# A change to a kernel

A Trainium2 kernel in Tile for eight cores. Each change is traced through the code before it is run; then its result is given, and at the end why.

## The inputs

From the reference program:

~~~python
D_MODEL = 2048
BATCH = 1
SEQ = 256
DEPTH = 1
MIX_W = D_MODEL // 2
DIFF_HEADS = 8
DIFF_HEAD_DIM = MIX_W // DIFF_HEADS // 2
DIFF_V_DIM = 2 * DIFF_HEAD_DIM
CONV_CH = MIX_W
CONV_WIDTH = 31
RET_HEADS = 8
RET_HEAD_DIM = MIX_W // RET_HEADS
N_BRANCH = 3
XATTN_HEADS = 4
XATTN_HEAD_DIM = D_MODEL // XATTN_HEADS
MEM_TOKENS = 256
FFN_HIDDEN = -(-8 * D_MODEL // (3 * 256)) * 256
ROPE_THETA = 10000.0
Q_BLOCK = 128
RET_CHUNK = 128
EPS = 1e-6
NEG_INF = -1e30
IN_SPLITS = [MIX_W, MIX_W, MIX_W,
             2 * CONV_CH,
             MIX_W, MIX_W, MIX_W, MIX_W,
             N_BRANCH * D_MODEL]
IN_COLS = sum(IN_SPLITS)
kernel_name = "hybrid_diffattn_conformer_retention_block"
_drawn_inputs = setup_float32
def setup_float32(seed: int = 0) -> dict:
    key = jax.random.key(0)
    ks = jax.random.split(key, 24)
    f32 = jnp.float32
    def nrm(k, shape, fan_in):
        return jax.random.normal(k, shape, f32) * fan_in ** -0.5
    def gain(k, shape):
        return 1.0 + 0.02 * jax.random.normal(k, shape, f32)
    return {
        "x": jax.random.normal(ks[0], (BATCH, SEQ, D_MODEL), f32),
        "mem": jax.random.normal(ks[1], (BATCH, MEM_TOKENS, D_MODEL), f32),
        "norm_mix": gain(ks[2], (DEPTH, D_MODEL)),
        "w_in": nrm(ks[3], (DEPTH, D_MODEL, IN_COLS), D_MODEL),
        "diff_lambda": 0.1 * jax.random.normal(ks[4], (DEPTH, 4, DIFF_HEAD_DIM), f32),
        "diff_subln": gain(ks[5], (DEPTH, DIFF_V_DIM)),
        "conv_w": nrm(ks[6], (DEPTH, CONV_WIDTH, CONV_CH), CONV_WIDTH),
        "conv_b": 0.02 * jax.random.normal(ks[7], (DEPTH, CONV_CH), f32),
        "conv_ln_g": gain(ks[8], (DEPTH, CONV_CH)),
        "conv_ln_b": 0.02 * jax.random.normal(ks[9], (DEPTH, CONV_CH), f32),
        "ret_gn_g": gain(ks[10], (DEPTH, MIX_W)),
        "w_branch": nrm(ks[11], (DEPTH, N_BRANCH, MIX_W, D_MODEL), MIX_W),
        "w_out": nrm(ks[12], (DEPTH, D_MODEL, D_MODEL), D_MODEL),
        "norm_xattn": gain(ks[13], (DEPTH, D_MODEL)),
        "norm_mem": gain(ks[14], (DEPTH, D_MODEL)),
        "xattn_wq": nrm(ks[15], (DEPTH, D_MODEL, D_MODEL), D_MODEL),
        "xattn_wkv": nrm(ks[16], (DEPTH, D_MODEL, 2 * D_MODEL), D_MODEL),
        "xattn_wo": nrm(ks[17], (DEPTH, D_MODEL, D_MODEL), D_MODEL),
        "norm_ffn": gain(ks[18], (DEPTH, D_MODEL)),
        "ffn_w13": nrm(ks[19], (DEPTH, D_MODEL, 2 * FFN_HIDDEN), D_MODEL),
        "ffn_w2": nrm(ks[20], (DEPTH, FFN_HIDDEN, D_MODEL), FFN_HIDDEN),
        "norm_final": gain(ks[21], (D_MODEL,)),
    }
def setup_float32(seed=0):
    import zlib
    import numpy as np
    out = dict(_drawn_inputs(seed))
    spreads = {}
    factors = {'norm_mix': 2.689,
     'diff_lambda': 8.0,
     'diff_subln': 5.912,
     'conv_b': 4.267,
     'conv_ln_g': 8.0,
     'conv_ln_b': 8.0,
     'ret_gn_g': 8.0,
     'norm_xattn': 8.0,
     'norm_mem': 8.0,
     'norm_ffn': 12.021,
     'norm_final': 7.615}
    for name, (base, spread) in spreads.items():
        noise = np.random.default_rng([zlib.crc32(name.encode()), seed]).standard_normal(out[name].shape)
        drawn = base * np.exp(spread * noise) if base else spread * noise
        out[name] = __import__('jax').numpy.asarray(drawn.astype(out[name].dtype))
    for name, factor in factors.items():
        out[name] = (out[name] * factor).astype(out[name].dtype)
    return out
def setup_inputs():
    return {k: jnp.asarray(v).astype(jnp.bfloat16) for k, v in setup_float32(0).items()}
~~~

## The kernel

This version passes the check below. Parts that the changes do not touch are left out, as marked.

~~~python
import math
import numpy as np
import ml_dtypes
import concourse.bass as bass
import concourse.tile as tile
from concourse import mybir
from concourse.replica_groups import get_cc_xor_peer_info
BF = mybir.dt.bfloat16
HF = mybir.dt.float16
F32 = mybir.dt.float32
ALU = mybir.AluOpType
ACTF = mybir.ActivationFunctionType
AX = mybir.AxisListType
GROUPS = [list(range(8))]
CORES = ("core_a", "core_b", "hbm")
EPS = 1e-6
HID = 704
def input_shard_spec():
    return {
        "x": (None, None, CORES),
        "mem": (None, None, CORES),
        "norm_mem": (None, CORES),
# ... lines 23 to 35 left out
def _tables():
    def bf(a):
        return np.asarray(a, np.float32).astype(ml_dtypes.bfloat16)
    ident = np.eye(128, dtype=np.float32)
    def rot(half, blocks):
        p = np.zeros((128, 128), np.float32)
        size = 2 * half
        for b in range(blocks):
            for i in range(half):
                p[b * size + i + half, b * size + i] = -1.0
                p[b * size + i, b * size + i + half] = 1.0
        return p
    mask = np.where(np.arange(128)[None, :] <= np.arange(128)[:, None], 0.0, -1e30)
    t = np.arange(256, dtype=np.float32)
    dinv = (10000.0 ** (-np.arange(0, 64, 2, dtype=np.float32) / 64)).astype(np.float32)
    rinv = (1.0 / (10000.0 ** np.linspace(0.0, 1.0, 64, dtype=np.float32))).astype(np.float32)
    dang = (t[:, None] * dinv[None, :]).astype(np.float32).T
    rang = (t[:, None] * rinv[None, :]).astype(np.float32).T
# ... lines 54 to 58 left out
    trig = np.concatenate([cosd, sind, cosr, sinr], 1).astype(np.float16)
    lg = np.log1p(-np.exp2(-5.0 - np.arange(8, dtype=np.float64)))
    i = np.arange(128)[None, :]
    j = np.arange(128)[:, None]
# ... lines 63 to 68 left out
def kernel(tc, ins, outs):
# ... lines 70 to 79 left out
    own_sp, pair_sp = pid % 2, pid // 2
    own_pe, peer_pe = pid_pe % 2, (pid_pe + 1) % 2
    own_dve = pid_dve % 2
    x = ins["x"]
    mem = ins["mem"]
    w_in = ins["w_in"]
    OFF = {'wca': 0, 'wcb': 4096, 'wrq': 8192, 'wrk': 12288, 'wtk': 16384, 'wdq': 28672, 'wdk': 32768, 'wg0': 36864, 'wg1': 45056, 'wg2': 53248, 'w13': 0, 'aa0': 45056, 'wkv': 61440, 'wo': 45056, 'gfin': 69632, 'aT0': 73728, 'aT1': 75264, 'wb': 77824, 'aa1': 77824, 'xr': 114944, 'rbs': 124160, 'ms': 139520, 'mn': 140544, 'mpay': 141568, 'sjunk': 142592, 'sjunk2': 143104, 'xpay': 123136, 'mr': 90112, 'x1a0': 98304, 'x1a1': 102528, 'diag': 98560, 'oa0': 106752, 'oa1': 110848, 'xT': 106752, 'o0': 106752, 'o1': 110848, 'wq': 114944, 'wout': 131328, 'w2': 114944, 'both0': 137472, 'cabS': 143616, 'cabR': 144640, 'rqkS': 145664, 'rqkR': 146688, 'dqkS': 147712, 'dqkR': 148736, 'tkS': 149760, 'tkR': 162304, 'both1': 138496, 'yall': 139520, 'x2a0': 139520, 'x2a1': 143744, 'mga0': 151808, 'mga1': 156032, 'cst': 151808, 'csta': 153856, 'fa0': 151808, 'fa1': 156032, 'tabs': 160256, 'packed': 164352, 'x10': 164352, 'x11': 165376, 'mgd0': 166400, 'rgs': 167168, 'yc': 168192, 'u': 169216, 'rq_o': 169792, 'rk_o': 170304, 'dq_o': 170816, 'dk_o': 171328, 'x20': 167168, 'x21': 168192, 'x2h0': 169216, 'x2h1': 169728, 'x2l0': 170240, 'x2l1': 170752, 'oT0': 171264, 'x1p0': 57344, 'x1p1': 57888, 'x2p0': 58432, 'x2p1': 58976, 'fp0': 59520, 'fp1': 60064, 'fact0': 90112, 'fth00': 98560, 'fth01': 99968, 'fact1': 94336, 'fth10': 101376, 'fth11': 102784, 'cmu': 155904, 'kh': 160256, 'vh': 162304, 'wsrc': 151808}
    from contextlib import ExitStack
    with ExitStack() as st:
        P_ = st.enter_context(tc.tile_pool(name="main", bufs=1))
        BIG = st.enter_context(tc.tile_pool(name="big", bufs=1))
        class P:
            @staticmethod
            def tile(shape, dtype, name):
                if name in OFF:
                    return BIG.tile(shape, dtype, name=name, offset=OFF[name])
                return P_.tile(shape, dtype, name=name)
        st.enter_context(tc.manual_schedule(engines={mybir.EngineType.PE, mybir.EngineType.Pool, mybir.EngineType.DVE, mybir.EngineType.Activation}))
        WK = st.enter_context(tc.tile_pool(name="wk", bufs=2))
        nhalf = P.tile([128, 4], F32, name="nhalf")
        nc.gpsimd.memset(nhalf[:], -0.5)
        def rsq(dst, src):
            nc.gpsimd.tensor_tensor(dst, src, nhalf[0:src.shape[0], 0:src.shape[1]], op=ALU.pow)
        PS = st.enter_context(tc.tile_pool(name="ps", bufs=1, space=bass.MemoryType.PSUM))
        def psA(shape, name, dtype=F32):
            return PS.tile(shape, dtype, name=name, tag="A", bufs=4)
        def psB(shape, name, dtype=F32):
            return PS.tile(shape, dtype, name=name, tag="B", bufs=2)
        def psC(shape, name, dtype=F32):
            return PS.tile(shape, dtype, name=name, tag="C", bufs=2)
        loads = []
        depth = [3]
        def load(dst, src, hold=None):
            d = nc.sync.dma_start(out=dst, in_=src)
            if hold is not None:
                tc.add_manual_dep(
# ... lines 116 to 119 left out
            if len(loads) >= depth[0]:
                tc.add_manual_dep(
# ... lines 122 to 124 left out
                )
            loads.append(d)
            return d
        ident = P.tile([128, 128], BF, name="ident")
        nc.scalar.dma_start(out=ident[:], in_=ident_d[:, :])
        xs = P.tile([128, 2, 256], BF, name="xs")
        nc.sync.dma_start(out=xs[:], in_=x[0, :, :].rearrange("(t p) c -> p t c", p=128))
        ms = P.tile([128, 2, 256], BF, name="ms")
        nc.sync.dma_start(out=ms[:], in_=mem[0, :, :].rearrange("(t p) c -> p t c", p=128))
        gv = P.tile([18, 128], BF, name="gv")
        nc.scalar.dma_start(out=gv[0:16, :], in_=ins["norm_mix"][0, :].rearrange("(k p) -> k p", p=128))
        nc.scalar.dma_start(out=gv[16:18, :], in_=ins["norm_mem"][0, :].rearrange("(k p) -> k p", p=128))
        def halfload(dst, col0, hold=None):
            load(dst, w_in[0, bass.ds(own_sp * 1024, 1024), bass.ds(pair_sp * 256 + col0, 256)].rearrange("(k p) c -> p k c", p=128), hold)
        wca = P.tile([128, 8, 256], BF, name="wca"); halfload(wca[:], 3072)
        wg = {}
        def gload(b):
            w_ = P.tile([128, 16, 256], BF, name=f"wg{b}")
            for hh in range(2):
                row = own_sp * 1024 if hh == 0 else (1 - own_sp) * 1024
                load(w_[:, hh * 8:hh * 8 + 8, :],
                     w_in[0, bass.ds(row, 1024), bass.ds(pid * 256 + 9216 + b * 2048, 256)].rearrange("(k p) c -> p k c", p=128))
            wg[b] = w_
        class Exchange:
            def __init__(self, outs, stream):
                self.ctx = tc.collective(replica_groups=GROUPS, shared_outs=outs, sems=len(outs), stream=stream)
                self.cc = self.ctx.__enter__()
            def gather(self, i, dst, src):
                inc = self.cc.remote_dma_broadcast_einops(dst, src, remote_sem=self.cc.sems[i], repeat="R p f -> S p R f")
                self.cc.wait_inc(self.cc.sems[i], inc, acquire=[dst])
            def swap(self, i, dst):
                for arm in tc.SwitchCoreId([mybir.EngineType.Pool], n=128):
                    par = arm.logical % 2
                    peer = get_cc_xor_peer_info(arm.logical, 1)
                    self.cc.remote_dma(dst[:, par], dst[:, par], remote_sem=self.cc.sems[i], pid=peer.peer_pid,
                                       routing_id=peer.peer_routing_id, dma_engine_mask=peer.peer_dma_mask)
                    self.cc.wait_inc(self.cc.sems[i], bin(peer.peer_dma_mask).count("1"), acquire=[dst[:, 1 - par]])
            def pair(self, i, dst, mine):
                for arm in tc.SwitchCoreId([mybir.EngineType.Pool], n=128):
                    peer = get_cc_xor_peer_info(arm.logical, 1)
                    self.cc.remote_dma(dst, mine, remote_sem=self.cc.sems[i], pid=peer.peer_pid,
                                       routing_id=peer.peer_routing_id, dma_engine_mask=peer.peer_dma_mask)
                    self.cc.wait_inc(self.cc.sems[i], bin(peer.peer_dma_mask).count("1"), acquire=[dst])
            def close(self):
                self.ctx.__exit__(None, None, None)
        ident16 = P.tile([128, 128], HF, name="ident16")
        identf = P.tile([128, 128], F32, name="identf")
        wsrc = P.tile([128, 256], HF, name="wsrc")
        nc.vector.memset(wsrc[:], 0.0)
        def warm(n, name, src=None):
            src = dec if src is None else src
            p = psC([128, 256], name)
            for i in range(n):
                nc.tensor.matmul(p[:], lhsT=src[:, 0:128], rhs=src[:], start=True, stop=True)
        sts = [P.tile([128, 2], F32, name=f"st{i}") for i in range(2)]
        sta = [P.tile([128, 8, 2], F32, name=f"sta{i}") for i in range(2)]
        xr = P.tile([128, 8, 2, 256], BF, name="xr")
        mr = P.tile([128, 8, 2, 256], HF, name="mr")
        x0 = Exchange([sta[0][:], xr[:], sta[1][:]], "g")
        nc.gpsimd.tensor_copy(identf[:], ident[:])
        warm(14, "warm0", wsrc)
        gcol = P.tile([128, 18], F32, name="gcol")
        def columns(src, name, dtype, idn):
            p = psA([128, 2, 256], f"{name}_tp", dtype)
            for t in range(2):
                for c in range(2):
                    nc.tensor.transpose(p[:, c, t * 128:(t + 1) * 128], src[:, t, c * 128:(c + 1) * 128], idn[:])
            return p
        def gained(p, g0, name, dtype):
            pay = P.tile([128, 2, 256], dtype, name=f"{name}pay")
            for c in range(2):
                d = nc.vector.tensor_scalar(pay[:, c, :], p[:, c, :], gcol[:, g0 + c:g0 + c + 1], None, op0=ALU.mult)
            return pay, d
        sjunk = P.tile([128, 256], BF, name="sjunk")
        sjunk2 = P.tile([128, 256], BF, name="sjunk2")
        def squares_act(src, i, t):
            nc.scalar.activation(sjunk[:], src[:, t, :], ACTF.Square, scale=2048 ** -0.5, accum_out=sts[i][:, t:t + 1])
        def rstd(i):
            r = P.tile([128, 2], F32, name=f"rstd{i}")
            nc.vector.tensor_reduce(r[:], sta[i][:].rearrange("p r f -> p f r"), axis=AX.X, op=ALU.add)
            nc.vector.tensor_scalar(r[:], r[:], EPS, None, op0=ALU.add)
            rsq(r[:], r[:])
            return r
        def spread(r, name):
            p = psB([128, 256], name)
            for t in range(2):
                nc.tensor.matmul(p[:, t * 128:(t + 1) * 128], lhsT=r[:, t:t + 1].broadcast_to([128, 128]), rhs=identf[:], start=True, stop=True)
            return p
        squares_act(xs, 0, 0)
        nc.vector.scalar_tensor_tensor(sjunk2[:], in0=xs[:, 1, :], scalar=1.0 / 2048, in1=xs[:, 1, :], op0=ALU.mult, op1=ALU.mult, accum_out=sts[0][:, 1:2])
        x0.gather(0, sta[0][:], sts[0][:])
        px_ = columns(xs, "x", BF, ident)
        xpay = P.tile([128, 2, 256], BF, name="xpay")
        xpay_done = nc.vector.tensor_copy(xpay[:], px_[:])
        x0.gather(1, xr[:].rearrange("p r a b -> p r (a b)"), xpay[:].rearrange("p a b -> p (a b)"))
        squares_act(ms, 1, 0)
        squares_act(ms, 1, 1)
        x0.gather(2, sta[1][:], sts[1][:])
        pt = psC([128, 18], "pt_g", BF)
        nc.tensor.transpose(pt[:], gv[:], ident[0:18, 0:18])
        nc.vector.tensor_copy(gcol[:, 0:8], pt[:, bass.ds(own_dve * 8, 8)])
        nc.vector.tensor_copy(gcol[:, 8:16], pt[:, bass.ds((1 - own_dve) * 8, 8)])
        nc.vector.tensor_copy(gcol[:, 16:18], pt[:, 16:18])
        xres = P.tile([128, 2, 256], F32, name="xres")
        nc.scalar.copy(xres[:], px_[:])
        warm(16, "warm1", wsrc)
        rx = rstd(0)
        rbx = spread(rx, "rbx")
        rbs = P.tile([128, 256], F32, name="rbs")
        nc.scalar.copy(rbs[:], rbx[:])
        xT = P.tile([128, 16, 256], HF, name="xT")
        def scale_x(hh, ks):
            for k in ks:
                row = own_dve * 8 if hh == 0 else (1 - own_dve) * 8
                nc.vector.scalar_tensor_tensor(xT[:, hh * 8 + k, :], in0=xr[:].rearrange("p r a b -> p (r a) b")[:, bass.ds(row + k, 1), :].rearrange("p o b -> p (o b)"),
                                               scalar=gcol[:, hh * 8 + k:hh * 8 + k + 1], in1=rbs[:], op0=ALU.mult, op1=ALU.mult)
        scale_x(0, range(8))
        nc.gpsimd.tensor_copy(ident16[:], ident[:])
        x0.close()
        wcb = P.tile([128, 8, 256], BF, name="wcb"); halfload(wcb[:], 4096, xpay_done)
        depth[0] = 2
        wrq = P.tile([128, 8, 256], BF, name="wrq"); halfload(wrq[:], 5120)
        sv = P.tile([32, 128], BF, name="sv")
        nc.sync.dma_start(out=sv[0:31, :], in_=ins["conv_w"][0, :, :])
        nc.sync.dma_start(out=sv[31:32, :], in_=ins["conv_b"][:, :])
        packed = P.tile([128, 384], BF, name="packed")
        nc.sync.dma_start(out=packed[:], in_=packed_d[:, :])
        rotd, rotr, mask = packed[:, 0:128], packed[:, 128:256], packed[:, 256:384]
        wrk = P.tile([128, 8, 256], BF, name="wrk"); halfload(wrk[:], 6144)
        wtk = P.tile([128, 8, 3, 256], BF, name="wtk")
        for i, col in enumerate((7168, 8192, 2048)):
            halfload(wtk[:, :, i, :], col)
        tabs = P.tile([128, 4, 256], HF, name="tabs")
        nc.sync.dma_start(out=tabs[:].rearrange("p a b -> p (a b)"), in_=trig_d[:, :])
        dec = P.tile([128, 256], HF, name="dec")
        nc.sync.dma_start(out=dec[:], in_=dec_d[bass.ds(pid * 128, 128), :])
        dl = P.tile([128, 4, 64], BF, name="dl")
        nc.sync.dma_start(
# ... lines 263 to 265 left out
        sw = P.tile([8, 128], BF, name="sw")
        for r0, src in enumerate(("conv_ln_g", "conv_ln_b", "ret_gn_g", "diff_subln")):
            nc.sync.dma_start(out=sw[r0:r0 + 1, :], in_=ins[src][:, :])
        nc.sync.dma_start(out=sw[4:6, :], in_=ins["norm_xattn"][0, :].rearrange("(k p) -> k p", p=128))
        nc.sync.dma_start(out=sw[6:8, :], in_=ins["norm_ffn"][0, :].rearrange("(k p) -> k p", p=128))
        depth[0] = 2
        wdq = P.tile([128, 8, 256], BF, name="wdq"); halfload(wdq[:], 0)
        wdk = P.tile([128, 8, 256], BF, name="wdk"); halfload(wdk[:], 1024)
        for b in (2, 0, 1):
            gload(b)
        def kparts(dst, src, pieces=2):
            ks = 16 // pieces
            return [(dst[:, hh * ks:(hh + 1) * ks, :],
                     src[hh * ks * 128:(hh + 1) * ks * 128, :].rearrange("(k p) c -> p k c", p=128)) for hh in range(pieces)]
        def kload(dst, src, pieces=2):
            for a in kparts(dst, src, pieces):
                load(*a)
        wb = P.tile([128, 3, 8, 256], BF, name="wb")
        for b in (2, 0, 1):
            load(wb[:, b], ins["w_branch"][0, b, :, :].rearrange("(k p) c -> p k c", p=128))
        wkv = P.tile([128, 16, 512], BF, name="wkv")
        def kvload(s_):
            for hh in range(2):
                load(wkv[:, hh * 8:hh * 8 + 8, s_ * 256:(s_ + 1) * 256],
                     ins["xattn_wkv"][0, hh * 1024:(hh + 1) * 1024, bass.ds(pid * 256 + s_ * 2048, 256)].rearrange("(k p) c -> p k c", p=128))
        depth[0] = 2
        kvload(0)
        wout = P.tile([128, 16, 256], BF, name="wout"); kload(wout[:], ins["w_out"][0, :, :])
        kvload(1)
        wq = P.tile([128, 16, 512], BF, name="wq"); kload(wq[:], ins["xattn_wq"][0, :, :], 4)
        def xk(k):
            return xT[:, k, :]
        def half_mm(w_, who, name):
            p = psA([128, 256], name)
            for k in range(8):
                nc.tensor.matmul(p[:], lhsT=w_[:, k, bass.ds(who * 128, 128)], rhs=xk(k), start=k == 0, stop=k == 7)
            return p
        def half_pair(ws, who, name):
            ps = [psA([128, 256], f"{name}{c}") for c in range(len(ws))]
            for k in range(8):
                for p, w_ in zip(ps, ws):
                    nc.tensor.matmul(p[:], lhsT=w_[:, k, bass.ds(who * 128, 128)], rhs=xk(k), start=k == 0, stop=k == 7)
            return ps
        def give(i, ws, name):
            S = P.tile([128, 2, 256], HF, name=f"{name}S")
            ps = half_pair(ws, peer_pe, f"p{name}g")
            for c, p in enumerate(ps):
                nc.scalar.copy(S[:, c, :], p[:])
            px.pair(i, recv[name][:].rearrange("p a b -> p (a b)"), S[:].rearrange("p a b -> p (a b)"))
        def keep(ws, name):
            return [half_mm(w_, own_pe, f"p{name}{c}k") for c, w_ in enumerate(ws)]
        def rope_raw(p, other, name):
            raw = WK.tile([128, 256], HF, name=f"{name}_raw", tag="b", bufs=5)
            nc.vector.tensor_tensor(raw[:], p[:], other, op=ALU.add)
            return raw
        def rope_rot(raw, rotm, ti, name, scale=1.0):
            pr_ = psC([128, 256], f"{name}_rot")
            nc.tensor.matmul(pr_[:], lhsT=rotm, rhs=raw[:], start=True, stop=True)
            t1 = WK.tile([128, 256], F32, name=f"{name}_t1", tag="f", bufs=8)
            nc.vector.scalar_tensor_tensor(t1[:], in0=raw[:], scalar=scale, in1=tabs[:, ti, :], op0=ALU.mult, op1=ALU.mult)
            return pr_, t1
        def rope_fin(pr_, t1, ti, name, scale=1.0):
            t2 = WK.tile([128, 256], F32, name=f"{name}_t2", tag="f", bufs=8)
            nc.vector.scalar_tensor_tensor(t2[:], in0=pr_[:], scalar=scale, in1=tabs[:, ti + 1, :], op0=ALU.mult, op1=ALU.mult)
            o = P.tile([128, 256], HF, name=f"{name}_o")
            nc.vector.tensor_tensor(o[:], t1[:], t2[:], op=ALU.add)
            return o
        recv = {n: P.tile([128, 2, w], HF, name=f"{n}R") for n, w in (("cab", 256), ("rqk", 256), ("tk", 384), ("dqk", 256))}
        cst = P.tile([128, 4], F32, name="cst")
        csta = P.tile([128, 8, 4], F32, name="csta")
        px = Exchange([recv["cab"][:], recv["rqk"][:], recv["tk"][:], recv["dqk"][:], csta[:], mr[:]], "p")
        ones = P.tile([128, 128], BF, name="ones")
        nc.gpsimd.memset(ones[:], 1.0)
        u = P.tile([128, 286], HF, name="u")
        nc.vector.memset(u[:, 0:30], 0.0)
        sel = P.tile([128, 64], F32, name="sel")
        nc.vector.tensor_copy(sel[:], identf[:, bass.ds((pid_dve % 2) * 64, 64)])
        scol = P.tile([128, 40], F32, name="scol")
        pt2 = psC([128, 32], "pt_s", BF)
        nc.tensor.transpose(pt2[:], sv[:], ident[0:32, 0:32])
        nc.vector.tensor_copy(scol[:, 0:32], pt2[:])
        def exchanged(i, ws, name, pool, split=False):
            S = P.tile([128, 2, 256], HF, name=f"{name}S")
            kept = []
            for c, w_ in enumerate(ws):
                pg, pk = psA([128, 256], f"p{name}{c}g"), pool([128, 256], f"p{name}{c}k")
                for ks in ([[k] for k in range(8)] if split and c == 0 else [range(8)]):
                    for p, who in ((pg, peer_pe), (pk, own_pe)):
                        for k in ks:
                            nc.tensor.matmul(p[:], lhsT=w_[:, k, bass.ds(who * 128, 128)], rhs=xk(k), start=k == 0, stop=k == 7)
                nc.scalar.copy(S[:, c, :], pg[:])
                kept.append(pk)
            px.pair(i, recv[name][:].rearrange("p a b -> p (a b)"), S[:].rearrange("p a b -> p (a b)"))
            return kept
        pca, pcb = exchanged(0, (wca, wcb), "cab", psC, True)
        diag = P.tile([128, 31, 128], BF, name="diag")
        def taps_diag(taps):
            for k in taps:
                nc.vector.tensor_scalar(diag[:, k, :], ident[:], scol[:, k:k + 1], 0.5, op0=ALU.mult, op1=ALU.mult)
        taps_diag(range(18))
        cb = WK.tile([128, 256], F32, name="cb", tag="f", bufs=8)
        nc.vector.tensor_tensor(cb[:], pcb[:], recv["cab"][:, 1, :], op=ALU.add)
        ca = WK.tile([128, 256], F32, name="ca", tag="f", bufs=8)
        nc.vector.tensor_tensor(ca[:], pca[:], recv["cab"][:, 0, :], op=ALU.add)
        cth = WK.tile([128, 256], F32, name="cth", tag="f", bufs=8)
# ... lines 371 to 375 left out
        tks = P.tile([128, 2, 384], HF, name="tks")
        rgs = P.tile([128, 2, 128], F32, name="rgs")
        def tk_mm(ps, i):
            for t in range(2):
                for who, p in zip((peer_pe, own_pe), (ps["g", t], ps["k", t])):
                    for k in range(8):
                        nc.tensor.matmul(p[:, i, :], lhsT=xk(k)[:, t * 128:(t + 1) * 128], rhs=wtk[:, k, i, bass.ds(who * 128, 128)], start=k == 0, stop=k == 7)
        def tk_fin(t, p):
            nc.vector.tensor_tensor(tks[:, t, :], p[:].rearrange("p a b -> p (a b)"), recv["tk"][:, t, :], op=ALU.add)
        def tk_gate(t):
            th = WK.tile([128, 128], F32, name=f"rgth{t}", tag="rgth")
            nc.scalar.activation(th[:], tks[:, t, 128:256], ACTF.Tanh, scale=0.5)
            nc.vector.scalar_tensor_tensor(rgs[:, t, :], in0=th[:], scalar=1.0, in1=tks[:, t, 128:256], op0=ALU.add, op1=ALU.mult)
        yrT = P.tile([128, 256], HF, name="yrT")
        def ret_scores(t):
            sc = []
            for kb in range(t + 1):
                p = psB([128, 128], f"prs{t}{kb}")
                nc.tensor.matmul(p[:], lhsT=rkT[:, kb * 128:(kb + 1) * 128], rhs=rqT[:, t * 128:(t + 1) * 128], start=True, stop=True)
                s_ = WK.tile([128, 128], HF, name=f"rsc{t}{kb}", tag=f"rsc{kb}")
                d0 = 0 if kb == t else 128
                nc.vector.tensor_tensor(s_[:], p[:], dec[:, d0:d0 + 128], op=ALU.mult)
                sc.append(s_)
            return sc
        def ret_out(t, sc):
            py = psB([128, 128], f"pry{t}")
            for kb in range(t + 1):
                nc.tensor.matmul(py[:], lhsT=sc[kb][:], rhs=tks[:, kb, 0:128], start=kb == 0, stop=kb == t)
            bs = WK.tile([128, 6], F32, name=f"rbs{t}", tag="rbs")
            nc.vector.bn_stats(bs[:], py[:])
            ba = WK.tile([128, 2], F32, name=f"rba{t}", tag="rba")
            nc.vector.bn_aggr(ba[:], bs[:])
            rs = WK.tile([128, 1], F32, name=f"rrs{t}", tag="rrs")
            nc.vector.tensor_scalar(rs[:], ba[:, 1:2], EPS, None, op0=ALU.add)
            rsq(rs[:], rs[:])
            return py, ba, rs
        def ret_norm(t, py, ba, rs):
            yn = WK.tile([128, 128], F32, name=f"ryn{t}", tag="ryn")
            nc.vector.tensor_scalar(yn[:], py[:], ba[:, 0:1], rs[:], op0=ALU.subtract, op1=ALU.mult)
            yb_ = WK.tile([128, 128], HF, name=f"ryb{t}", tag="ryb")
            nc.vector.scalar_tensor_tensor(yb_[:], in0=yn[:], scalar=0.5, in1=rgs[:, t, :], op0=ALU.mult, op1=ALU.mult)
            return yb_
        def ret_T(t, yb_):
            pT = psC([128, 128], f"pryT{t}", HF)
            nc.tensor.transpose(pT[:], yb_[:], ident16[:])
            nc.scalar.activation(yrT[:, t * 128:(t + 1) * 128], pT[:], ACTF.Copy, scale=scol[:, 34:35])
        gth = P.tile([128, 3, 2, 256], HF, name="gth")
        halves = [(b, c, hh) for b in (2, 0, 1) for c in range(2) for hh in range(2)]
        pgate = {}
        def fill(n):
            for _ in range(n):
                b, c, hh = halves.pop(0)
                if hh == 0:
                    pgate[b, c] = psA([128, 256], f"pg{b}{c}")
                p = pgate[b, c]
                for k in range(hh * 8, hh * 8 + 8):
                    nc.tensor.matmul(p[:], lhsT=wg[b][:, k, c * 128:(c + 1) * 128], rhs=xT[:, k, :], start=k == 0, stop=k == 15)
                if hh == 1:
                    nc.scalar.activation(gth[:, b, c, :], p[:], ACTF.Tanh, scale=0.5)
        yaT = P.tile([128, 256], HF, name="yaT")
        def diff_scores(t):
            kw = (t + 1) * 128
            ps = [psB([128, 256], f"pds{t}{m}") for m in range(2)]
            for m, p in enumerate(ps):
                sl = slice(m * 64, m * 64 + 64)
                if t == 1:
# ... lines 442 to 444 left out
            mx = WK.tile([128, 2], F32, name=f"dmx{t}", tag="dmx")
            for m, p in enumerate(ps):
                nc.vector.tensor_reduce(mx[:, m:m + 1], p[:, 0:kw], axis=AX.X, op=ALU.max, negate=True)
            e = WK.tile([128, 2, 256], HF, name=f"de{t}", tag="de")
            sm = WK.tile([128, 2], F32, name=f"dsm{t}", tag="dsm")
            for m, p in enumerate(ps):
                nc.scalar.activation(e[:, m, 0:kw], p[:, 0:kw], ACTF.Exp, bias=mx[:, m:m + 1], accum_out=sm[:, m:m + 1])
            return e, sm
        def diff_weights(t, e, sm):
            nc.vector.reciprocal(sm[:], sm[:])
            dg = WK.tile([128, 2, 128], HF, name=f"ddg{t}", tag="ddg")
            nc.vector.tensor_scalar(dg[:, 0, :], ident16[:], sm[:, 0:1], None, op0=ALU.mult)
            nc.vector.tensor_scalar(dg[:, 1, :], ident16[:], sm[:, 1:2], nlam[:], op0=ALU.mult, op1=ALU.mult)
            return e, dg
        def diff_T(t, edg):
            e, dg = edg
            kw = (t + 1) * 128
            pT = psC([128, 256], f"pdwT{t}")
            for kb in range(t + 1):
                for m in range(2):
                    nc.tensor.matmul(pT[:, kb * 128:(kb + 1) * 128], lhsT=e[:, m, kb * 128:(kb + 1) * 128], rhs=dg[:, m, :], start=m == 0, stop=m == 1)
            wT = WK.tile([128, 256], HF, name=f"dwT{t}", tag="b", bufs=5)
            nc.vector.tensor_copy(wT[:, 0:kw], pT[:, 0:kw])
            return wT
        def diff_out(t, wT):
            py = psA([128, 128], f"pdy{t}")
            for kb in range(t + 1):
                nc.tensor.matmul(py[:], lhsT=wT[:, kb * 128:(kb + 1) * 128], rhs=tks[:, kb, 256:384], start=kb == 0, stop=kb == t)
            jk = WK.tile([128, 128], F32, name=f"djk{t}", tag="djk")
            s2 = WK.tile([128, 1], F32, name=f"ds2{t}", tag="ds2")
            nc.scalar.activation(jk[:], py[:], ACTF.Square, accum_out=s2[:])
            nc.vector.tensor_scalar(s2[:], s2[:], 1.0 / 128, EPS, op0=ALU.mult, op1=ALU.add)
            rsq(s2[:], s2[:])
            return py, s2
        def diff_norm(t, py, s2):
            yn = WK.tile([128, 128], HF, name=f"dyn{t}", tag="dyn")
            nc.vector.tensor_scalar(yn[:], py[:], s2[:], None, op0=ALU.mult)
            return yn
        def diff_fin(t, yn):
            pT2 = psC([128, 128], f"pdyT{t}", HF)
            nc.tensor.transpose(pT2[:], yn[:], ident16[:])
            nc.scalar.activation(yaT[:, t * 128:(t + 1) * 128], pT2[:], ACTF.Copy, scale=sub8[:])
        def kv_k(c, mid=None):
            p = psA([128, 256], f"pk{c}")
            for k in range(16):
                if k == 8 and mid:
                    mid()
                nc.tensor.matmul(p[:], lhsT=wkv[:, k, c * 128:(c + 1) * 128], rhs=mr[:, k // 2, k % 2, :], start=k == 0, stop=k == 15)
            nc.vector.tensor_copy(PAIR[0][:, bass.ds(own_dve, 1), c, :].rearrange("p o f -> p (o f)"), p[:])
        def kv_v(t, mid=None):
            p = psA([128, 256], f"pv{t}")
            for k in range(16):
                if k == 8 and mid:
                    mid()
                nc.tensor.matmul(p[:], lhsT=mr[:, k // 2, k % 2, t * 128:(t + 1) * 128], rhs=wkv[:, k, 256:512], start=k == 0, stop=k == 15)
            return nc.vector.tensor_copy(PAIR[1][:, bass.ds(own_dve, 1), t, :].rearrange("p o f -> p (o f)"), p[:])
        mparts, pbr = {}, {}
        def branch(t, b):
            ts_ = slice(t * 128, (t + 1) * 128)
            p = psA([128, 2, 128], f"pbr{t}{b}")
            for c in range(2):
                for R in range(8):
                    nc.tensor.matmul(p[:, c, :], lhsT=wb[:, b, R, c * 128:(c + 1) * 128], rhs=yall[:, b, R, ts_], start=R == 0, stop=R == 7)
            pbr[t, b] = p
        def finish(t, b):
            ts_ = slice(t * 128, (t + 1) * 128)
            p = pbr[t, b]
            m = WK.tile([128, 2, 128], F32, name=f"mg{t}{b}", tag="f", bufs=8)
            nc.vector.scalar_tensor_tensor(m[:], in0=gth[:, b, :, ts_], scalar=1.0, in1=p[:], op0=ALU.add, op1=ALU.mult)
            mparts[t, b] = m
            if b == 0:
                nc.vector.tensor_tensor(m[:], m[:], mparts[t, 2][:], op=ALU.add)
        def merge(t):
            mg = P.tile([128, 2, 128], HF, name=f"mgd{t}")
            d = nc.vector.tensor_tensor(mg[:], mparts[t, 0][:], mparts[t, 1][:], op=ALU.add)
            xm.gather(t, mga[t][:], mg[:].rearrange("p a b -> p (a b)"))
            return d
        ptk = {(w, t): psA([128, 3, 128], f"ptk{t}{w}") for t in range(2) for w in "gk"}
        tk_mm(ptk, 0)
        rqraw = rope_raw(prq, recv["rqk"][:, 0, :], "rq")
        rkraw = rope_raw(prk, recv["rqk"][:, 1, :], "rk")
        tk_mm(ptk, 1)
        rqr = rope_rot(rqraw, rotr, 2, "rq")
        rkr = rope_rot(rkraw, rotr, 2, "rk")
        rqT = rope_fin(*rqr, 2, "rq")
        rkT = rope_fin(*rkr, 2, "rk")
        scale_x(1, range(4, 8))
        tk_mm(ptk, 2)
        tkS = P.tile([128, 2, 384], HF, name="tkS")
        for t in range(2):
            nc.scalar.copy(tkS[:, t, :], ptk["g", t][:].rearrange("p a b -> p (a b)"))
        px.pair(2, recv["tk"][:].rearrange("p a b -> p (a b)"), tkS[:].rearrange("p a b -> p (a b)"))
        pt3 = psC([128, 8], "pt_w", BF)
        nc.tensor.transpose(pt3[:], sw[:], ident[0:8, 0:8])
        nc.vector.tensor_copy(scol[:, 32:40], pt3[:])
        rsc0 = ret_scores(0)
        lnh = P.tile([128, 2], F32, name="lnh")
        nc.vector.tensor_scalar_mul(lnh[:], scol[:, 32:34], 0.5)
        sub8 = P.tile([128, 1], F32, name="sub8")
        nc.vector.tensor_scalar_mul(sub8[:], scol[:, 35:36], 0.8)
        lp = P.tile([128, 2, 64], F32, name="lp")
        nc.vector.tensor_tensor(lp[:], dl[:, 0::2, :], dl[:, 1::2, :], op=ALU.mult)
        ls = P.tile([128, 2], F32, name="ls")
        nc.vector.tensor_reduce(ls[:], lp[:], axis=AX.X, op=ALU.add)
        le = P.tile([128, 2], F32, name="le")
# ... lines 550 to 556 left out
        nlam = P.tile([128, 1], F32, name="nlam")
        nc.vector.scalar_tensor_tensor(nlam[:], in0=le[:, 1:2], scalar=-0.2, in1=le[:, 0:1], op0=ALU.add, op1=ALU.subtract)
        pdq = half_mm(wdq, own_pe, "pdqk0k")
        ro0 = ret_out(0, rsc0)
        ro1 = ret_out(1, rsc1)
        pdk = half_mm(wdk, own_pe, "pdqk1k")
        pconv = psA([128, 256], "pconv")
        def conv_mm(taps):
            for k in taps:
                nc.tensor.matmul(pconv[:], lhsT=diag[:, k, :], rhs=u[:, k:k + 256], start=k == 0, stop=k == 30)
# ... lines 567 to 580 left out
        rcm = P.tile([128, 2], F32, name="rcm")
        nc.vector.tensor_scalar_min(rcm[:], rx[:], 1.0)
        rc2 = P.tile([128, 2], F32, name="rc2")
        nc.vector.tensor_tensor(rc2[:], rcm[:], rcm[:], op=ALU.mult)
        rce = P.tile([128, 2], F32, name="rce")
        nc.vector.tensor_scalar_mul(rce[:], rc2[:], 512 * EPS)
        nc.vector.tensor_scalar_mul(rc2[:], rc2[:], 512.0 / 2048)
        yc = P.tile([128, 256], F32, name="yc")
        nc.vector.tensor_scalar(yc[:], pconv[:], scol[:, 31:32], None, op0=ALU.add)
        ycb = WK.tile([128, 2, 256], HF, name="ycb", bufs=1)
        nc.scalar.activation(ycb[:, 0, :], pconv[:], ACTF.Identity, bias=scol[:, 31:32])
        nc.scalar.activation(ycb[:, 1, :], pconv[:], ACTF.Square, bias=scol[:, 31:32])
        pb = psB([128, 256], "prxb")
        for t in range(2):
            nc.tensor.matmul(pb[:, t * 128:(t + 1) * 128], lhsT=rcm[:, t:t + 1].broadcast_to([128, 128]), rhs=identf[:], start=True, stop=True)
        grx = P.tile([128, 2, 256], F32, name="grx")
        for c in range(2):
            nc.vector.tensor_scalar(grx[:, c, :], pb[:], scol[:, 36 + c:37 + c], None, op0=ALU.mult)
        fill(1)
        rm = rstd(1)
        mn = P.tile([128, 2, 256], HF, name="mn")
        for t in range(2):
            nc.vector.tensor_scalar(mn[:, t, :], ms[:, t, :], rm[:, t:t + 1], None, op0=ALU.mult)
        mpay, _d = gained(columns(mn, "m", HF, ident16), 16, "m", HF)
        px.gather(5, mr[:].rearrange("p r a b -> p r (a b)"), mpay[:].rearrange("p a b -> p (a b)"))
        pst = psC([128, 4], "pst")
        for i in range(4):
            nc.tensor.matmul(pst[:, i:i + 1], lhsT=ycb[:, i // 2, (i % 2) * 128:(i % 2 + 1) * 128], rhs=ones[:, 0:1], start=True, stop=True)
        nc.vector.tensor_copy(cst[:], pst[:])
        px.gather(4, csta[:], cst[:])
        px.close()
        yall = P.tile([128, 3, 8, 256], HF, name="yall")
        xy = Exchange([yall[:, 0], yall[:, 1], yall[:, 2]], "y")
        xy.gather(2, yall[:, 2], yrT[:])
        fill(1)
        dw0 = diff_weights(0, *d0)
        wT0 = diff_T(0, dw0)
# ... lines 618 to 623 left out
        csm = WK.tile([128, 4], F32, name="csm")
        nc.vector.tensor_reduce(csm[:], csta[:].rearrange("p r f -> p f r"), axis=AX.X, op=ALU.add)
        nc.vector.tensor_scalar(csm[:], csm[:], 1.0 / 1024, None, op0=ALU.mult)
        cm2 = WK.tile([128, 2], F32, name="cm2")
# ... lines 628 to 635 left out
        yn1 = diff_norm(1, *do1)
        pcs = psB([128, 512], "pcs")
        for i in range(4):
            nc.tensor.matmul(pcs[:, i * 128:(i + 1) * 128], lhsT=csm[:, i:i + 1].broadcast_to([128, 128]), rhs=identf[:], start=True, stop=True)
        cmu = P.tile([128, 2, 256], F32, name="cmu")
        nc.scalar.copy(cmu[:].rearrange("p a b -> p (a b)"), pcs[:])
        diff_fin(1, yn1)
        ycn = WK.tile([128, 256], F32, name="ycn", tag="f", bufs=8)
        nc.vector.tensor_tensor(ycn[:], yc[:], cmu[:, 0, :], op=ALU.subtract)
        nc.vector.tensor_tensor(ycn[:], ycn[:], cmu[:, 1, :], op=ALU.mult)
        zh = WK.tile([128, 256], F32, name="zh", tag="f", bufs=8)
        nc.vector.tensor_scalar(zh[:], ycn[:], lnh[:, 0:1], lnh[:, 1:2], op0=ALU.mult, op1=ALU.add)
        zth = WK.tile([128, 256], F32, name="zth", tag="f", bufs=8)
        nc.scalar.activation(zth[:], zh[:], ACTF.Tanh)
        ybT = P.tile([128, 256], HF, name="ybT")
        nc.vector.scalar_tensor_tensor(ybT[:], in0=zth[:], scalar=1.0, in1=zh[:], op0=ALU.add, op1=ALU.mult)
        xy.gather(0, yall[:, 0], yaT[:])
        xy.gather(1, yall[:, 1], ybT[:])
        fill(3)
        branch(0, 2)
# ... lines 656 to 659 left out
        w13 = P.tile([128, 16, 2 * HID], BF, name="w13")
        w13_parts = []
        for q4 in range(16):
            hh, s_, k0 = q4 // 8, q4 // 4 % 2, q4 % 4 * 4
            w13_parts.append((w13[:, k0:k0 + 4, s_ * HID + hh * 352:s_ * HID + (hh + 1) * 352],
                              ins["ffn_w13"][0, k0 * 128:(k0 + 4) * 128, bass.ds(pid * HID + s_ * 5632 + hh * 352, 352)]
                              .rearrange("(k p) c -> p k c", p=128)))
        def feed(n, hold=None):
            for _ in range(min(n, len(w13_parts))):
                load(*w13_parts.pop(0), hold=hold)
        PW = 264
        par_pe = pid_pe % 2
        def pack_pre(pay, val, gcols, name, factor=None):
            sq = WK.tile([128, 2, 128], BF, name=f"{name}_sq", tag="b", bufs=5)
            nc.scalar.activation(sq[:], val, ACTF.Square)
            if factor is not None:
                nc.vector.tensor_tensor(pay[:, 0:256].rearrange("p (a b) -> p a b", a=2), val[:], factor, op=ALU.mult)
                return sq
            for c in range(2):
                nc.vector.tensor_scalar(pay[:, c * 128:(c + 1) * 128], val[:, c, :], gcols[:, c:c + 1], None, op0=ALU.mult)
            return sq
        def pack_post(pay, sq, name):
            p = psB([128, 1], f"{name}_ps")
            for c in range(2):
                nc.tensor.matmul(p[:], lhsT=sq[:, c, :], rhs=ones[:, 0:1], start=c == 0, stop=c == 1)
            return nc.vector.tensor_copy(pay[:, 256:258].bitcast(F32), p[:])
        def wout_mm(t, mga, mid=None):
            ts_ = slice(t * 128, (t + 1) * 128)
            p = psA([128, 2, 128], f"pwo{t}")
            for c in range(2):
                if c == 1 and mid:
                    mid()
                for k in range(16):
                    nc.tensor.matmul(p[:, c, :], lhsT=wout[:, k, c * 128:(c + 1) * 128], rhs=mga[:, k // 2, (k % 2) * 128:(k % 2 + 1) * 128], start=k == 0, stop=k == 15)
            x1 = P.tile([128, 2, 128], F32, name=f"x1{t}")
            nc.vector.scalar_tensor_tensor(x1[:], in0=p[:], scalar=0.5, in1=xres[:, :, ts_], op0=ALU.mult, op1=ALU.add)
            pay = P.tile([128, PW], HF, name=f"x1p{t}")
# ... lines 697 to 699 left out
        def x1_send(t, pay, sq):
            d = pack_post(pay, sq, f"x1{t}")
            xx.gather(t, x1a[t][:].bitcast(F32), pay[:].bitcast(F32))
            return d
        def q_mm(t, x1a, mid=None):
            pq = psA([128, 4, 64], f"pq{t}")
            for d in range(4):
                if d == 2 and mid:
                    mid()
                for k in range(16):
                    nc.tensor.matmul(pq[:, d, :], lhsT=wq[:, k, d * 128:(d + 1) * 128],
                                     rhs=x1a[:, k // 2, bass.ds(par_pe * 64 + (k % 2) * 128, 64)], start=k == 0, stop=k == 15)
            qT = WK.tile([128, 4, 64], HF, name=f"qT{t}", tag="b", bufs=5)
            nc.scalar.copy(qT[:], pq[:])
            ss = WK.tile([128, 1], F32, name=f"xss{t}", tag="xss")
            nc.vector.tensor_reduce(ss[:], x1a[:, :, 256:258].bitcast(F32).rearrange("p r o -> p (r o)"), axis=AX.X, op=ALU.add)
            nc.vector.tensor_scalar(ss[:], ss[:], rc2[:, t:t + 1], rce[:, t:t + 1], op0=ALU.mult, op1=ALU.add)
            psel = psB([64, 1], f"psel{t}")
            nc.tensor.matmul(psel[:], lhsT=sel[:], rhs=ss[:], start=True, stop=True)
            sc = WK.tile([64, 1], F32, name=f"xsc{t}", tag="xsc")
# ... lines 720 to 722 left out
        def scores_mm(t, qT):
            p = psB([64, 256], f"pxs{t}")
            for d in range(4):
                nc.tensor.matmul(p[:], lhsT=qT[:, d, :], rhs=PAIR[0][:, d // 2, d % 2, :], start=d == 0, stop=d == 3)
            return p
        def softmax(t, p, sc):
            mx = WK.tile([64, 1], F32, name=f"xmx{t}", tag="xmx")
            nc.vector.tensor_reduce(mx[:], p[:], axis=AX.X, op=ALU.max)
            nc.vector.scalar_tensor_tensor(mx[:], in0=mx[:], scalar=-1.0, in1=sc[:], op0=ALU.mult, op1=ALU.mult)
            e = WK.tile([64, 256], HF, name=f"xe{t}", tag="b", bufs=5)
            sm = WK.tile([64, 1], F32, name=f"xsm{t}", tag="xsm")
            nc.scalar.activation(e[:], p[:], ACTF.Exp, bias=mx[:], scale=sc[:], accum_out=sm[:])
            nc.vector.reciprocal(sm[:], sm[:])
            dg = WK.tile([64, 64], HF, name=f"xdg{t}", tag="xdg")
            nc.vector.tensor_scalar(dg[:], ident16[0:64, 0:64], sm[:], None, op0=ALU.mult)
            return e, dg
        def pT_(t, edg):
            e, dg = edg
            pT = psC([128, 2, 64], f"pxT{t}")
            for mt in range(2):
                nc.tensor.matmul(pT[:, mt, :], lhsT=e[:, mt * 128:(mt + 1) * 128], rhs=dg[:], start=True, stop=True)
            wT = WK.tile([128, 2, 64], HF, name=f"xwT{t}", tag="b", bufs=5)
            nc.vector.tensor_copy(wT[:], pT[:])
            return wT
        def pv(t, wT):
            po = psB([128, 4, 64], f"pxo{t}")
            for d in range(4):
                for mt in range(2):
                    nc.tensor.matmul(po[:, d, :], lhsT=PAIR[1][:, d // 2, mt, (d % 2) * 128:(d % 2 + 1) * 128], rhs=wT[:, mt, :], start=mt == 0, stop=mt == 1)
            oT = P.tile([128, 4, 64], HF, name=f"oT{t}")
            d = nc.scalar.copy(oT[:], po[:])
            xx.gather(3 + t, oa[t][:].rearrange("p r a b -> p r (a b)"), oT[:].rearrange("p a b -> p (a b)"))
            return d
        def wo_mm(t, oa, x1, mid=None):
            p = psA([128, 2, 128], f"pxwo{t}")
            for c in range(2):
                if c == 1 and mid:
                    mid()
                for k in range(16):
# ... lines 762 to 764 left out
            x2 = P.tile([128, 2, 128], F32, name=f"x2{t}")
            nc.vector.tensor_tensor(x2[:], p[:], x1[:], op=ALU.add)
            pay = P.tile([128, PW], BF, name=f"x2p{t}")
# ... lines 768 to 770 left out
        def x2_send(t, x2, pay, sq):
            d = pack_post(pay, sq, f"x2{t}")
            xx.gather(5 + t, x2a[t][:].bitcast(F32), pay[:].bitcast(F32))
            if t == 0:
                feed(16, d)
            hi = P.tile([128, 2, 128], BF, name=f"x2h{t}")
            nc.scalar.copy(hi[:], x2[:])
            lo = P.tile([128, 2, 128], BF, name=f"x2l{t}")
            nc.vector.tensor_tensor(lo[:], x2[:], hi[:], op=ALU.subtract)
            return x2a[t], hi, lo
        def ffn1(t, x2a, mids={}):
            ss = WK.tile([128, 1], F32, name=f"fss{t}", tag="fss")
            nc.vector.tensor_reduce(ss[:], x2a[:, :, 256:258].bitcast(F32).rearrange("p r o -> p (r o)"), axis=AX.X, op=ALU.add)
            r = WK.tile([128, 2], F32, name=f"fr{t}", tag="fr")
# ... lines 785 to 787 left out
            act = P.tile([128, 768], BF, name=f"fact{t}")
            nc.vector.memset(act[:, 640:768], 0.0)
            for hh in range(2):
                pp = []
                for s in range(2):
                    p = None
                    for k in range(16):
                        if (hh, s, k) in mids:
                            mids[hh, s, k]()
                        if p is None:
                            p = psA([128, 352], f"pf{t}{hh}{s}")
                        nc.tensor.matmul(p[:], lhsT=x2a[:, k // 2, (k % 2) * 128:(k % 2 + 1) * 128],
                                         rhs=w13[:, k, s * HID + hh * 352:s * HID + (hh + 1) * 352], start=k == 0, stop=k == 15)
                    pp.append(p)
                th = P.tile([128, 352], F32, name=f"fth{t}{hh}")
# ... lines 803 to 809 left out
        def act_send(t, act):
            aT = P.tile([128, 6, 128], BF, name=f"aT{t}")
            pT = psC([128, 6, 128], f"pfT{t}", BF)
            for j in range(6):
                nc.tensor.transpose(pT[:, j, :], act[:, j * 128:(j + 1) * 128], ident[:])
            nc.vector.tensor_copy(aT[:, 0:3, :], pT[:, 0:3, :])
            d = nc.scalar.copy(aT[:, 3:6, :], pT[:, 3:6, :])
            if t == 0:
                w2load(range(5, 8), d)
                load(gfin[:], ins["norm_final"][bass.ds(pid * 256, 256)].unsqueeze(0).broadcast_to([128, 256]))
            ax.gather(t, aa[t][:].rearrange("p r a b -> p r (a b)"), aT[:].rearrange("p a b -> p (a b)"))
        def ffn2(t, aa, hi, lo, mid=None):
# ... lines 822 to 825 left out
            both = P.tile([128, 4, 128], BF, name=f"both{t}")
# ... lines 827 to 834 left out
            pay = P.tile([128, PW], BF, name=f"fp{t}")
            nc.vector.memset(pay[:, 256:PW], 0.0)
            nc.vector.tensor_tensor(pay[:, 0:256], p[:], gfin[:], op=ALU.mult)
            jk = WK.tile([128, 256], F32, name=f"fjk{t}", tag="f", bufs=8)
            nc.scalar.activation(jk[:], p[:], ACTF.Square, accum_out=pay[:, 256:258].bitcast(F32))
            final[0].gather(t, fa[t][:].bitcast(F32), pay[:].bitcast(F32))
            ss = WK.tile([128, 1], F32, name=f"gss{t}", tag="gss")
# ... lines 842 to 844 left out
            o = P.tile([128, 8, 256], BF, name=f"o{t}")
# ... lines 846 to 853 left out
        mga = [P.tile([128, 8, 256], HF, name=f"mga{t}") for t in range(2)]
# ... lines 855 to 863 left out
        wo = P.tile([128, 16, 256], BF, name="wo")
# ... lines 865 to 869 left out
        PAIR = [P.tile([128, 2, 2, 256], HF, name=n) for n in ("kh", "vh")]
        x1a = [P.tile([128, 8, PW], HF, name=f"x1a{t}") for t in range(2)]
        oa = [P.tile([128, 8, 4, 64], HF, name=f"oa{t}") for t in range(2)]
        x2a = [P.tile([128, 8, PW], BF, name=f"x2a{t}") for t in range(2)]
# ... lines 874 to 877 left out
        def send1(t):
            d = x1_send(t, x1s[t][1], x1s[t][2])
            feed(4, d)
        def send2(t):
            r2[t] = x2_send(t, *x2s[t])
        kv_k(0)
        def first():
            x1s[0] = wout_mm(0, mga[0])
# ... lines 886 to 910 left out
        gfin = P.tile([128, 256], BF, name="gfin")
        w2 = P.tile([128, 44, 256], BF, name="w2")
        def w2load(rs, hold=None):
            for R in rs:
                load(w2[:, R * 5:R * 5 + 5, :], ins["ffn_w2"][0, R * HID:R * HID + 640, :].rearrange("(k p) c -> p k c", p=128), hold=hold)
# ... lines 916 to 919 left out
        aa = [P.tile([128, 8, 6, 128], BF, name=f"aa{t}") for t in range(2)]
        ax = Exchange([aa[0][:], aa[1][:]], "a")
        act1 = ffn1(1, x2a[1], {(0, 1, 0): lambda: act_send(0, act0)})
        fa = [P.tile([128, 8, PW], BF, name=f"fa{t}") for t in range(2)]
        final = []
        def send3():
            act_send(1, act1)
            ax.close()
            final.append(Exchange([fa[0][:], fa[1][:]], "x"))
# ... lines 929 to 932 left out
~~~

## The check

Each version is built for the chip and then run in the instruction-level simulator with its race detector on. The run must end, and the outputs must be finite and agree with the reference within bounds. A version can fail by a data race, a semaphore race, a deadlock, NaN or inf, wrong values, a read of memory that it has not written, or a refusal by the build. The simulator fills memory that was never written with NaN and refuses most reads of bytes that still belong to an earlier tile. Tile gives a tile its slot at its first write; tiles of one tag take their slots in the order in which the code first writes them, while other ready work may be reordered; a deadlock over slots is found when the kernel is built.

## Change 1, to the kernel above

~~~diff
--- before.py
+++ after.py
@@ -185,7 +185,7 @@
         warm(14, "warm0", wsrc)
         gcol = P.tile([128, 18], F32, name="gcol")
         def columns(src, name, dtype, idn):
-            p = psA([128, 2, 256], f"{name}_tp", dtype)
+            p = psB([128, 2, 256], f"{name}_tp", dtype)
             for t in range(2):
                 for c in range(2):
                     nc.tensor.transpose(p[:, c, t * 128:(t + 1) * 128], src[:, t, c * 128:(c + 1) * 128], idn[:])
@@ -347,14 +347,26 @@
         def exchanged(i, ws, name, pool, split=False):
             S = P.tile([128, 2, 256], HF, name=f"{name}S")
             kept = []
+            def mm(p, w_, who, ks):
+                for k in ks:
+                    nc.tensor.matmul(p[:], lhsT=w_[:, k, bass.ds(who * 128, 128)], rhs=xk(k), start=k == 0, stop=k == 7)
             for c, w_ in enumerate(ws):
-                pg, pk = psA([128, 256], f"p{name}{c}g"), pool([128, 256], f"p{name}{c}k")
-                for ks in ([[k] for k in range(8)] if split and c == 0 else [range(8)]):
-                    for p, who in ((pg, peer_pe), (pk, own_pe)):
-                        for k in ks:
-                            nc.tensor.matmul(p[:], lhsT=w_[:, k, bass.ds(who * 128, 128)], rhs=xk(k), start=k == 0, stop=k == 7)
+                pg = psA([128, 256], f"p{name}{c}g")
+                if split:
+                    kept.append(pool([128, 256], f"p{name}{c}k"))
+                if split and c == 0:
+                    for k in range(8):
+                        mm(pg, w_, peer_pe, [k])
+                        mm(kept[c], w_, own_pe, [k])
+                else:
+                    mm(pg, w_, peer_pe, range(8))
+                    if split:
+                        mm(kept[c], w_, own_pe, range(8))
                 nc.scalar.copy(S[:, c, :], pg[:])
-                kept.append(pk)
+            if not split:
+                for c, w_ in enumerate(ws):
+                    kept.append(pool([128, 256], f"p{name}{c}k"))
+                    mm(kept[c], w_, own_pe, range(8))
             px.pair(i, recv[name][:].rearrange("p a b -> p (a b)"), S[:].rearrange("p a b -> p (a b)"))
             return kept
         pca, pcb = exchanged(0, (wca, wcb), "cab", psC, True)
@@ -523,17 +535,23 @@
         tk_mm(ptk, 0)
         rqraw = rope_raw(prq, recv["rqk"][:, 0, :], "rq")
         rkraw = rope_raw(prk, recv["rqk"][:, 1, :], "rk")
+        rm = rstd(1)
+        mn = P.tile([128, 2, 256], HF, name="mn")
+        for t in range(2):
+            nc.vector.tensor_scalar(mn[:, t, :], ms[:, t, :], rm[:, t:t + 1], None, op0=ALU.mult)
         tk_mm(ptk, 1)
         rqr = rope_rot(rqraw, rotr, 2, "rq")
         rkr = rope_rot(rkraw, rotr, 2, "rk")
         rqT = rope_fin(*rqr, 2, "rq")
         rkT = rope_fin(*rkr, 2, "rk")
+        mpay, _d = gained(columns(mn, "m", HF, ident16), 16, "m", HF)
         scale_x(1, range(4, 8))
         tk_mm(ptk, 2)
         tkS = P.tile([128, 2, 384], HF, name="tkS")
         for t in range(2):
             nc.scalar.copy(tkS[:, t, :], ptk["g", t][:].rearrange("p a b -> p (a b)"))
         px.pair(2, recv["tk"][:].rearrange("p a b -> p (a b)"), tkS[:].rearrange("p a b -> p (a b)"))
+        px.gather(5, mr[:].rearrange("p r a b -> p r (a b)"), mpay[:].rearrange("p a b -> p (a b)"))
         pt3 = psC([128, 8], "pt_w", BF)
         nc.tensor.transpose(pt3[:], sw[:], ident[0:8, 0:8])
         nc.vector.tensor_copy(scol[:, 32:40], pt3[:])
@@ -597,12 +615,6 @@
         for c in range(2):
             nc.vector.tensor_scalar(grx[:, c, :], pb[:], scol[:, 36 + c:37 + c], None, op0=ALU.mult)
         fill(1)
-        rm = rstd(1)
-        mn = P.tile([128, 2, 256], HF, name="mn")
-        for t in range(2):
-            nc.vector.tensor_scalar(mn[:, t, :], ms[:, t, :], rm[:, t:t + 1], None, op0=ALU.mult)
-        mpay, _d = gained(columns(mn, "m", HF, ident16), 16, "m", HF)
-        px.gather(5, mr[:].rearrange("p r a b -> p r (a b)"), mpay[:].rearrange("p a b -> p (a b)"))
         pst = psC([128, 4], "pst")
         for i in range(4):
             nc.tensor.matmul(pst[:, i:i + 1], lhsT=ycb[:, i // 2, (i % 2) * 128:(i % 2 + 1) * 128], rhs=ones[:, 0:1], start=True, stop=True)
~~~

### Trace

1. Hunks in order.
   - Hunk 1: `columns` takes its PSUM tile from tag B (2 slots) instead of tag A (4 slots). Its two uses are `x_tp` (bf16) and `m_tp` (fp16), each [128,2,256], 1024 bytes per partition.
   - Hunk 2: `exchanged` is rewritten. With `split` the matmul order stays. Without it, all `pg` products and their copies come first, then the kept products. Tags A and `pool`, tile S.
   - Hunk 3: `rstd(1)`, `mn`, `mpay` and `px.gather(5, ...)` move up among the `tk_mm` calls. This touches `sta[1]`, `ms`, `mn`, `mpay`, `mr`, `px` semaphore 5 and the Pool, DVE and PE queues.
   - Hunk 4: the old copy of those lines is removed.

2. Does `x_tp` fit tag B, and can `rbx` still get a slot? One tile is 2 x 256 x 2 = 1024 bytes, inside a 2 KiB bank. The first B tiles are `x_tp` and `rbx`, so each takes one of the two slots. `x_tp` is read by `xpay_done = nc.vector.tensor_copy(xpay[:], px_[:])` and `nc.scalar.copy(xres[:], px_[:])`. `rbx` is read by `nc.scalar.copy(rbs[:], rbx[:])`. All three reads depend only on work already issued, so both slots come free before any later B tile. The reads of one bank by DVE and ACT are two accesses to one tile, which Tile orders by its bank tracking.

3. Are the transposes legal in the new bank? `nc.tensor.transpose(p[:, c, t*128:...])` writes unit-step runs of 128 two-byte elements starting at even offsets, and source, identity and output dtypes agree (`ident` bf16 for x, `ident16` fp16 for m). The Trainium skill's PSUM page says that such a transpose overwrites whatever its flag, and that unit-step even runs land at their own addresses. The next matmul tile in that bank, such as `prs00`, starts with `start=True`, so leftover written-bits do not enter a sum.

4. Hunk 2, split call: `exchanged(0, (wca, wcb), "cab", psC, True)`. For c=0, k=0: `pg` with start, `kept[0]` with start; k=3: both accumulate; k=7: both stop. `kept.append` precedes use, so `kept[0]` exists. For c=1, `mm(pg, ..., range(8))`, then `kept[1]`. That is the old order. Each group has its own tile and therefore its own bank, so one start does not clear another group's bits. S[:,0] and S[:,1] are both copied before `px.pair`. It returns two tiles for `pca, pcb`.

5. Hunk 2, non-split call. The call that makes `prq`, `prk` lies in left-out lines (371 to 375 or nearby), so its pool is not visible. By hand with any tag: `pg0` 8 matmuls and copy to S[:,0]; `pg1` 8 matmuls and copy to S[:,1]; then `kept[0]`, k from 0 to 7 with start at 0 and stop at 7; then `kept[1]`. Indices are `w_[:, k, own*128 .. +128]`, columns 0 to 255, in bounds.
   - Pool psA: four A tiles, `pg0, pg1, pk0, pk1`. The first two are released by ACT copies; `ptk` then needs the latter two, released by `rope_raw` on DVE. Those need `recv["rqk"]`, which waits for S and the peer, not for `ptk`. No cycle.
   - Pool psB: the predecessors are `x_tp` and `rbx`, both closed in step 2.
   - Pool psC: predecessors such as `pca`, `pcb` are released by the `ca` and `cb` adds, which need pair 0 only.
   So the unseen choice of tag does not produce a cycle in the printed lines.

6. Is every input of the moved block ready? `rstd(1)` reads `sta[1]`; `x0.gather(2, sta[1][:], sts[1][:])` holds the wait with `acquire=[dst]`, and `x0.close()` is far above. `ms` is loaded at the start and read already by `squares_act`. `gcol[:, 16:18]` is written by the copy from `pt`. `ident16` is written by Pool before `x0.close()`. `nhalf` is set first. `mr` and `px` are made before `exchanged(0)`. Each name is bound before its first read.

7. Do the fixed offsets collide at the earlier time? `ms` spans 139520 to 140544, `mn` 140544 to 141568, `mpay` 141568 to 142592, then `sjunk` at 142592. `wout` starts at 131328 with 8192 bytes and ends at 139520. `cabS` starts at 143616. `mr` spans 90112 to 98304: `wb` ends at 77824+12288 = 90112 and `diag` starts at 98560. The later owner `yall` (139520 to 151808) is still written after the moved lines, so Tile still orders it after the reads of `mn` and the send of `mpay`. No earlier tenant has these bytes.

8. Could remote writes into `mr` now arrive too early? A faster core may send before this core reaches its own gather. `mr[:]` is in the `shared_outs` list of `px`, opened before `exchanged(0)`, and pair 0, pair 1 and pair 2 all precede the gather on Pool. No other tile uses bytes 90112 to 98304 before. Readers `kv_k` and `kv_v` come after `acquire=[dst]`. Semaphore index 5 is used by this gather alone, so no other increment can satisfy its wait; indices 3 and 4 keep their own.

9. Can B hold `m_tp` where it now stands? PE order: `tk_mm 1`, the two rotations (tag C), four transposes into `m_tp`, `tk_mm 2`, `pt3`, `prs00`. If `prq` and `prk` are in B, they are released by `rope_raw`, which comes earlier on DVE than the moved lines. `m_tp` is released by the two `tensor_scalar` reads in `gained`, ahead of `scale_x(1, range(4, 8))`. `prs00` then finds a slot without waiting on anything later. Tag A holds four `ptk` tiles at this moment; keeping `m_tp` in A would have met those, but hunk 1 put it in B.

10. Suspected loop among queues: DVE waits for Pool's `rsq`, PE waits for `mn`, ACT waits for `tk_mm 2`, Pool waits for ACT. Following it: Pool runs pair 1, then `rsq`, then pair 2. `rsq` needs only the DVE reduce and add, which come before `mn`. `mn` releases the transposes, these release `tk_mm 2` on PE, that releases the `tkS` copies, and then pair 2 proceeds. The rotations need `rqraw`, `rkraw`; `rope_fin` needs the rotations, which PE issues before the transposes. The graph goes one way.

11. Across cores: Pool runs pair 1, rsq, pair 2, gather 5 in the same order everywhere. A core's `mpay` depends on nothing behind its own gather 5, so all eight reach it. Later `rsq` calls of `ret_out` queue behind it but nothing before it needs them. The pair for index 3 is in left-out lines; the printed lines show gather 4 after gather 5 as before.

12. What leaves with hunk 4? One A tile between the gate fills, one `rsq` on Pool and gather 5 before gather 4. `pst` and `cst` do not read `mn` or `mpay`, and `px.close()` still follows every printed gather. Removing an A tile only loosens that tag. No wait that protects another buffer goes away.

13. Values: the same operands, per-group summation order and rounding apply, so `mr`, `prq` and `prk` should hold the same numbers. The riskiest new access is the write of `m_tp` into tag B amid the `tk` work, closed by `rope_raw` preceding it on DVE and by the two reads in `gained`. Some risk rests with the unseen lines around the non-split call. No fault was found, so a pass is the forecast.

Verdict before the run: it passes the check (chance of passing: 86 in 100).

### Result

The version passed the check.

## Why change 1 passed

A near version deadlocked:

~~~text
concourse.bass_interp.DeadlockException: Deadlock detected!
Tile wq_272 (needed by I-273, InstDMACopy from kernel.py::113) is waiting for a slot of tag 'offset=114944 bytes=16384 bufs=1 align_bytes=32' of pool 'big' (bufs=1); live tiles on the bytes of that tag's free slots: rbs_207, xr_135.
Tile m_tp_1031 (needed by I-1032, InstMatmult from kernel.py::191) is waiting for a slot of tag 'A' of pool 'ps' (bufs=4); all of that tag's slots are held by ptk0g_936, ptk0k_937, ptk1g_938, ptk1k_939.
If the tiles on a line above must be live at the same time, raise bufs= for their tag or give some of them another tag.
[cut]
~~~

From that version to this one:

~~~diff
--- before.py
+++ after.py
@@ -186,5 +186,5 @@
         gcol = P.tile([128, 18], F32, name="gcol")
         def columns(src, name, dtype, idn):
-            p = psA([128, 2, 256], f"{name}_tp", dtype)
+            p = psB([128, 2, 256], f"{name}_tp", dtype)
             for t in range(2):
                 for c in range(2):
~~~

The place that could break is the PSUM slot for `m_tp`, because the moved block puts its transposes among the `tk_mm` calls. There tag A (`bufs=4`) is full: `ptk = {(w, t): psA(...)}` makes four tiles, all first written by `tk_mm(ptk, 0)` and none finished before `tk_mm(ptk, 2)`. Their readers, the `tkS` copies among them, need that last product, which stands behind the transposes on PE.

With `psA` in `columns`, the near version stopped at exactly this: `m_tp_1031` waits for tag A, whose slots are "held by ptk0g_936, ptk0k_937, ptk1g_938, ptk1k_939". PE cannot pass the transposes to reach `tk_mm(ptk, 2)`, so no slot comes free. The message's `wq_272` line looks like a load held up behind the same stall (likely).

The line that keeps it right is `p = psB([128, 2, 256], f"{name}_tp", dtype)`. Tag B has two slots. `x_tp` and `rbx` are released by reads that need nothing from the moved block, and `m_tp` by the two `tensor_scalar` reads in `gained`, before `ret_scores(0)` asks for B. In the kernel before the change the transposes stood in tag A after `tk_mm(ptk, 2)` and the `tkS` copies.

The rule, that a tile waits for a free slot of its tag, comes from the code's `bufs` and the message.

On a chip. No chip run of this version is shown, and a pass in the simulator leaves that open.

The trace in hindsight. The forecast was right, and step 9 decided it: "keeping `m_tp` in A would have met those" names the four `ptk` tiles that the near version's message lists.

Step 8 is false in "pair 0, pair 1 and pair 2 all precede the gather on Pool" as a protection: `wait_inc` by default holds no engine, so issue order shows no arrival. `acquire=[dst]` makes this core's later reads and writes of `mr` wait for the count; against a remote write that arrives early, the step's good ground is that no other tile uses those bytes before. Steps 10 and 11 lean on the same Pool order, but their graph needs no wait there.

Step 5 rests on left-out lines for the pool of `prq` and `prk`, and step 11 for index 3. The pass settles both doubts for the build and the simulator.

To carry over. To check when `tc.manual_schedule` fixes PE's order and transposes or matmuls are moved between the matmuls that write the parts of tiles which fill a PSUM tag: the moved tile's tag must have a slot which frees without any later instruction on PE.
